# A change to a kernel

A Trainium2 kernel in raw Bass. Each change is traced through the code before it is run; then its result is given, and at the end why.

## The inputs

From the reference program:

~~~python
D_MODEL = 1024
BATCH = 1
SEQ = 512
DEPTH = 2
N_MIXERS = 3
POOL_WINDOWS = (2, 4, 8, 16)
POOL_GROUPS = len(POOL_WINDOWS)
POOL_GROUP_DIM = D_MODEL // POOL_GROUPS
SGU_CHUNK = 128
SGU_WIDTH = D_MODEL
SGU_HEAD_DIM = 128
SGU_HEADS = SGU_WIDTH // SGU_HEAD_DIM
MLA_HEADS = 16
MLA_Q_LORA = 256
MLA_KV_LORA = 128
MLA_NOPE = 128
MLA_ROPE = 64
MLA_V = 128
ROPE_THETA = 10000.0
Q_BLOCK = 128
D_FF = 4 * D_MODEL
RMS_EPS = 1e-6
LN_EPS = 1e-5
MAX_POS_OFFSET = 4096
N_POOL_LAYERS = len(range(0, DEPTH, N_MIXERS))
N_SGU_LAYERS = len(range(1, DEPTH, N_MIXERS))
N_MLA_LAYERS = len(range(2, DEPTH, N_MIXERS))
DEPTH_2 = 1
HEAD_DIM = 64
D_ATTN = D_MODEL // 2
D_RWKV = D_MODEL - D_ATTN
N_Q_HEADS = D_ATTN // HEAD_DIM
N_KV_HEADS = max(1, N_Q_HEADS // 4)
Q_PER_KV = N_Q_HEADS // N_KV_HEADS
D_KV = N_KV_HEADS * HEAD_DIM
WINDOW = 128
BLOCK = 128
N_BUCKETS = 32
MAX_DISTANCE = 128
N_RWKV_HEADS = D_RWKV // HEAD_DIM
LORA_DECAY = 64
LORA_ICLR = 64
LORA_GATE = 128
def setup_inputs(seed=0):
    out = dict(first_inputs(seed))
    for name, value in second_inputs(seed + 1).items():
        if name != "x":
            out[name + "_2"] = value
    return out
def setup_inputs(seed=0):
    import zlib
    import numpy as np
    out = dict(_drawn_inputs(seed))
    spreads = {}
    factors = {'sgu_ln_g': 2.818,
     'sgu_ln_b': 8.0,
     'norm_mix_post_2': 3.461,
     'norm_ffn_pre_2': 3.413,
     'norm_ffn_post_2': 4.987,
     'sinks_2': 8.0,
     'ln_x_g_2': 4.145,
     'ln_x_b_2': 4.465,
     'conv_b_2': 3.446}
    for name, (base, spread) in spreads.items():
        noise = np.random.default_rng([zlib.crc32(name.encode()), seed]).standard_normal(out[name].shape)
        drawn = base * np.exp(spread * noise) if base else spread * noise
        out[name] = __import__('jax').numpy.asarray(drawn.astype(out[name].dtype))
    for name, factor in factors.items():
        out[name] = (out[name] * factor).astype(out[name].dtype)
    return out
~~~

## The kernel

This version passes the check below. Parts that the changes do not touch are left out, as marked.

~~~python
import math
from contextlib import ExitStack
import numpy as np
import concourse.bass as bass
from concourse import mybir
F32 = mybir.dt.float32
FR = mybir.dt.float32r
ACT = mybir.ActivationFunctionType
ALU = mybir.AluOpType
AX = mybir.AxisListType.X
P = 128
D = 1024
# ... lines 13 to 57 left out
    at = np.arange(P + 16)[None, :]
# ... lines 59 to 74 left out
SLABS = {"mlp0": 0, "sgu_in": 41, "sgu_out": 49, "mlp1": 53, "proj": 94, "w_out": 104, "ffn": 108}
N_SLABS = 168
GROUPS = {"mlp0": 0, "sgu_in": 10, "sgu_out": 14, "mlp1": 16, "proj": 26, "w_out": 31, "ffn": 33}
# ... lines 78 to 114 left out
    earlier = [r for r in range(s) if raw_slot(r) == raw_slot(s)]
# ... lines 116 to 123 left out
    return sum(count for (q, j), count in ADA1_UNITS.items() if stage_slab("mlp0", q, j) <= s)
# ... lines 125 to 135 left out
    count = {"act": 0, "dve": 0}
# ... lines 137 to 165 left out
WIDE_EMPTIED = [(WIDE_EMPTIER[name], sum(WIDE_EMPTIER[n] == WIDE_EMPTIER[name] for n, _ in WIDE[:x + 1]))
                for x, (name, _) in enumerate(WIDE)]
ADA_ORDER = (2, 0, 3, 1, 4, 5, 6, 8, 7, 9, 10, 11)
ADA_SLOT = (0, 1, 2, 3, 0, 2, 1, 3, 0, 2, 1, 3)
ADA1_LOADS = 24
ADA_SUMMED = (4,) * 4 + (1,) * 6 + (8,) * 2
ADA_STEPS = [m + (1 < m < 8) for m in ADA_SUMMED]
# ... lines 173 to 185 stand in the diff
MILESTONE = {name: n + 1 for names in MILESTONES.values() for n, name in enumerate(names)}
MILESTONE_OF = {name: engine for engine, names in MILESTONES.items() for name in names}
class Sems:
    def __init__(self, nc):
        self.nc, self.handles = nc, {}
    def __call__(self, name):
        if name in MILESTONE_OF:
            name = f"{MILESTONE_OF[name]}_milestone"
# ... lines 194 to 199 stand in the diff
    def on(self, ins):
        ins.then_inc(self.sem, 1)
        self.n += 1
        return self.n
class Quartered:
    def __init__(self, place, tmp, stage, between=None, raw_more=None):
# ... lines 206 to 228 left out
class Places:
    def __init__(self, nc):
        def keep(name, shape, dt=F32):
            return nc.alloc_sbuf_tensor(name, shape, dt)
        self.xT = keep("xT", [P, DT, T])
# ... lines 234 to 237 left out
        self.gain = keep("gain", [P, 48])
        self.rstd_diag = keep("rstd_diag", [P, 4, P])
        self.rstd_rows = keep("rstd_rows", [P, 4])
        self.scale_rows = keep("scale_rows", [P, 2, 4])
        self.tmp = keep("tmp", [P, 2, T])
        self.sink = keep("sink", [P, 8])
        self.c_act = keep("c_act", [P, DT])
        self.mean_ones = keep("mean_ones", [P, P])
        self.ones = keep("ones", [P, P])
        self.eps = keep("eps", [P, 3])
# ... lines 248 to 250 left out
        self.bank = nc.alloc_psum_tensor("bank", [P, 8, 512], F32)
        def stage(to, side=None):
# ... lines 253 to 263 left out
        ring = rings(0)
# ... lines 265 to 284 left out
        self.h_hi = place("h_hi", [P, DT, T], FR)
        self.h_lo = place("h_lo", [P, DT, T], FR)
# ... lines 287 to 296 left out
        self.sq_c = place("sq_c", [P, 4, T])
# ... lines 298 to 302 left out
        self.g_hi = place("g_hi", [P, DT, T], FR)
        self.g_lo = place("g_lo", [P, DT, T], FR)
# ... lines 305 to 316 left out
        self.scale = place("scale", [P, T])
# ... lines 318 to 339 left out
        self.bias = place_brief("bias", [P, 8, 256])
# ... lines 341 to 357 left out
        self.rows = place_s("rows", [P, 2, 3, 2, 2, 64])
# ... lines 359 to 377 left out
        w_hi = place("w_hi1", [P, 2, 4, 512], FR)
# ... lines 379 to 387 left out
        ring = rings(2)
# ... lines 389 to 393 left out
        self.conv = place("conv", [P, 2, T])
        s.close()
# ... lines 396 to 401 stand in the diff
        self.x_rows2 = self.xT[:, :, :].rearrange("p (n k) t -> p n (k t)", n=4)
        self.post_g, self.pre_g = (self.bT[:, 2 * q:2 * q + 2].rearrange("p i t -> p (i t)") for q in range(2))
        self.first_rstd = self.rstd_diag[:, :, :].rearrange("p j t -> p (j t)")
    def ring(self, s):
        hi, lo = self.rings[0 if s < SLABS["w_out"] else 1 if s < SLABS["ffn"] else 2]
        slot = s % 2 if s < SLABS["w_out"] else (s - SLABS["w_out"]) % 2
        return hi[slot], lo[slot]
# ... lines 409 to 422 left out
    def modv(self, layer, part, k):
        a = 54 * layer + 8 * part + k
        return self.mod[:, a:a + 1]
LAST_APART = (NORM_MIX1, NORM_MLP1)
LAST_ORDER = ((0, 0), (0, 1), (0, 2), (0, 3), (1, 2), (1, 3), (1, 0), (1, 1))
def additions(norm):
    return 6 if norm in LAST_APART else 7
def added(norm, k):
    return "dve_added", sum(additions(n) for n in ADDED_ON_DVE[:ADDED_ON_DVE.index(norm)]) + k
# ... lines 432 to 516 left out
        slot, place, before = raw_slot(s), m.raw_place(s), raw_before(s)
        if s in (4, 5):
            sy.wait_ge(sem("normed_lo"), 8)
            sy.wait_ge(sem("x_moved"), 16)
        elif slot >= 2 and s == SLABS["mlp1"] + slot:
            sy.wait_ge(sem("slab_used"), SLABS["mlp1"])
# ... lines 523 to 525 left out
            sy.wait_ge(sem("hi_made"), before + 1)
            sy.wait_ge(sem("lo_made"), before + 1)
# ... lines 528 to 547 left out
            sy.wait_ge(sem("hi_made"), stage_slab("mlp0", 3, 0))
            sy.wait_ge(sem("lo_made"), stage_slab("mlp0", 3, 0))
# ... lines 550 to 558 left out
def tensor_program(te, t, m, sem):
    bank, ident, ones = m.bank, m.ident, m.ones
    halves = [slice(0, 64), slice(64, 128)]
    def in_halves(out, stationary, moving, start, stop):
        for rr in halves:
            mm = te.matmul(out[rr], stationary[:, rr], moving, start=start, stop=stop, skip_group_check=True)
        return mm
    def emptied(group, n):
        engine, count = EMPTIED[group][n]
        te.wait_ge(sem(f"{engine}_emptied"), count)
    def slab(s, group, hi, lo, first, last, before_k=None, before_n=None, weights_stationary=True, k_outer=False, after_n=None, before_tile=None, after_k=None, b=0):
        w_hi, w_lo = m.ring(s)
        te.wait_ge(sem("hi_made"), s + 1)
        te.wait_ge(sem("lo_made"), s + 1)
        order = [(n, k) for k in range(4) for n in range(4)] if k_outer else [(n, k) for n in range(4) for k in range(4)]
        for n, k in order:
# ... lines 575 to 581 left out
            if weights_stationary:
                three = ((w_hi[:, k, tile], hi[:, k]), (w_hi[:, k, tile], lo[:, k]),
                         (w_lo[:, k, tile], hi[:, k]))
            else:
                three = ((hi[:, k, tile], w_hi[:, k]), (hi[:, k, tile], w_lo[:, k]),
# ... lines 587 to 593 stand in the diff
                after_n(n)
            if after_k and n == 3 and k < 3:
                after_k(k)
        mm.then_inc(sem("slab_used"), 1)
    def product(stage, q, name, block, b, before, start=True):
        s = product_slab(stage, q, name)
        st, slot = m.quartered[stage], BLOCK_SLOT[block.partition("_")[0]]
        w_hi, w_lo = m.ring(s)
        te.wait_ge(sem("hi_made"), s + 1)
        te.wait_ge(sem("lo_made"), s + 1)
        te.wait_ge(sem("block_hi"), block_count(stage, q, block))
        te.wait_ge(sem("block_lo"), block_count(stage, q, block))
        for n in range(2):
            before(n)
            tile = slice(P * n, P * n + P)
            for k in range(4):
                hi, lo = st.hi[:, slot, k, tile], st.lo[:, slot, k, tile]
                for j, (x, w) in enumerate(((hi, w_hi), (hi, w_lo), (lo, w_hi))):
                    mm = te.matmul(bank[:, b + n], x, w[:, k], start=start and k == 0 and j == 0, stop=k == 3 and j == 2,
                                   skip_group_check=True)
            if n == 0 and (stage, q, name) == ("ffn", 3, "a22"):
                mm.then_inc(sem("tile_full"), 1)
        mm.then_inc(sem("slab_used"), 1)
    def products(stage, q, last_group):
        def updated(q, name):
            def before(n):
# ... lines 620 to 633 left out
    def keep_busy(s, times, b=6):
        w_hi = m.ring(s)[0]
        te.wait_ge(sem("hi_made"), s + 1)
        for _ in range(times):
            te.matmul(bank[:, b], w_hi[:, 0, 0:P], w_hi[:, 0], start=True, stop=True)
    def norm_mean(norm, squares):
        name, count = added(norm, additions(norm))
        te.wait_ge(sem(name), count)
        apart = norm in LAST_APART
        for j in range(4):
            mm = in_halves(bank[:, 4, j:j + 1], squares[:, 3, P * j:P * j + P], m.mean_ones[:, 0:1], j == 0, not apart)
        if apart:
            te.wait_ge(sem("squared"), 8 * norm + 8)
            for j in range(4):
                mm = in_halves(bank[:, 4, j:j + 1], squares[:, 0, P * j:P * j + P], m.mean_ones[:, 0:1], False, True)
        mm.then_inc(sem("meaned"), 1)
    def norm_spread(norm):
        te.wait_ge(sem("diag_made"), norm + 1)
# ... lines 652 to 659 stand in the diff
        mm = te.transpose(bank[:, 7, P * j:P * j + P], m.vec_rows[:, j], ident)
    mm.then_inc(sem("vec_turned"), 1)
    te.wait_ge(sem("bands_in"), 16)
    te.wait_ge(sem("set_up"), MILESTONE["set_up"])
    te.matmul(bank[:, 4, 0:64].rearrange("p (g t) -> p g t", g=4), ones[:, :], m.bands[:, 0, :, 0:16],
              start=True, stop=True).then_inc(sem("band_summed"), 1)
# ... lines 666 to 678 left out
    def ada_rows(i):
        slot = ADA_SLOT[i]
        if i == 0:
            te.wait_ge(sem("silu_made"), MILESTONE["silu_made"])
# ... lines 683 to 686 left out
        for k in range(first, 8):
            strip = slice(32 * (k % 4), 32 * (k % 4) + 32)
            mm = te.matmul(bank[strip, 6 + i % 2], m.c_wide[:, k], m.ada_ring[:, slot, k], start=k < first + 4, stop=k >= 4,
                           skip_group_check=True)
# ... lines 691 to 741 left out
    te.wait_ge(sem("rel_masked"), MILESTONE["rel_masked"])
    te.wait_ge(sem("band_sums_copied"), MILESTONE["band_sums_copied"])
    te.matmul(bank[0:8, 4, 0:384], m.rel[:, :], m.buckets[:, :], start=True, stop=True).then_inc(sem("looked_up"), 1)
# ... lines 745 to 753 left out
    te.wait_ge(sem("table_made"), MILESTONE["table_made"])
# ... lines 755 to 758 left out
    mm.then_inc(sem("meaned"), 1)
# ... lines 760 to 769 left out
    def mlp(layer, norm):
# ... lines 771 to 782 left out
        for q in range(4):
            for g in range(2):
                group, s = g0 + 2 * q + g, stage_slab(stage, q, 2 * g)
                starting = layer == 0 and q + g == 0
                for k in range(2):
                    def before_n(n):
# ... lines 789 to 794 left out
                    def before_k(kk):
                        normed(norm, 4 * k + kk)
                    def after_n(n):
                        if q == plain and g == 0:
                            for o in turned.get((k, n), ()):
                                rows_back(layer, o)
# ... lines 801 to 808 stand in the diff
            if q < plain:
                products(stage, q, g0 + 2 * q + 1)
        for g in range(2):
            group, s = g0 + 8 + g, stage_slab(stage, plain, 4 + 2 * g)
            for k in range(2):
                def before_n(n):
                    emptied(group - 1, n)
                def before_k(kk):
                    te.wait_ge(sem("u_hi_made"), 8 * layer + 4 * k + kk + 1)
                    te.wait_ge(sem("u_lo_made"), 8 * layer + 4 * k + kk + 1)
                def after_n(n):
# ... lines 820 to 843 left out
    def two_slabs(name, g, hi, lo, before_k=None, weights_stationary=True, k_outer=False, beside=None):
        group, s = GROUPS[name] + g, SLABS[name] + 2 * g
        for k in range(2):
            def before_n(n):
                emptied(group - 1, n)
            def wait_k(kk):
                before_k(4 * k + kk)
            def after_n(n):
                if beside:
                    beside(k, n)
            slab(s + k, group, hi[:, 4 * k:4 * k + 4], lo[:, 4 * k:4 * k + 4], k == 0, k == 1,
                 wait_k if before_k else None, before_n, weights_stationary, k_outer and k == 0, after_n)
            after_n(3)
# ... lines 857 to 863 stand in the diff
            for q in range(2):
                mm = te.matmul(bank[:, 6 + q], ones[0:1, :], m.bs_row[0:1, 512 * q:512 * q + 512], start=True, stop=True)
            mm.then_inc(sem("bs_spread"), 1)
        elif (k, n) == (1, 1):
            te.wait_ge(sem("ws_masked"), MILESTONE["ws_masked"])
            te.wait_ge(sem("bs_copied"), MILESTONE["bs_copied"])
            for q in range(2):
                mm = te.matmul(bank[:, 6 + q], ones[:, :], m.wsT[:, 4 * q:4 * q + 4].rearrange("p h t -> p (h t)"), start=True, stop=True)
            mm.then_inc(sem("ws_summed"), 1)
# ... lines 873 to 891 left out
    two_slabs("sgu_in", 2, m.h_hi, m.h_lo)
    two_slabs("sgu_in", 3, m.h_hi, m.h_lo, beside=first_heads)
    ada1_sum(ADA1_LOADS)
# ... lines 895 to 906 stand in the diff
        te.wait_ge(sem("second_added"), 7)
        for j in range(4):
            mm = in_halves(bank[:, 4, 4 + j:5 + j], m.first_rstd[:, P * j:P * j + P], m.mean_ones[:, 0:1], True, True)
        mm.then_inc(sem("second_meaned"), 1)
    def scale_spread():
        te.wait_ge(sem("scale_diag"), MILESTONE["scale_diag"])
        te.matmul(m.rstd_bank, ones[:, :], m.first_rstd, start=True, stop=True).then_inc(sem("scale_spread"), 1)
    def first_spread():
        te.wait_ge(sem("scale_copied"), MILESTONE["scale_copied"])
# ... lines 916 to 921 left out
        te.wait_ge(sem("first_copied"), MILESTONE["first_copied"])
        for i in range(4):
            mm = te.matmul(bank[:, 4 + i], m.lora[0:64, P * i:P * i + P], m.zT[0:64, 0], start=True, stop=True)
        mm.then_inc(sem("decay_full"), 1)
    def rates():
        te.wait_ge(sem("decay_copied"), MILESTONE["decay_copied"])
        for i in range(4):
            mm = te.matmul(bank[:, 4 + i], m.lora[64:128, P * i:P * i + P], m.zT[64:128, 0], start=True, stop=True)
        mm.then_inc(sem("rates_full"), 1)
    def key_norms():
        te.wait_ge(sem("keys_squared"), MILESTONE["keys_squared"])
        te.wait_ge(sem("rates_copied"), MILESTONE["rates_copied"])
# ... lines 934 to 939 left out
        te.wait_ge(sem("key_norms_spread"), MILESTONE["key_norms_spread"])
# ... lines 941 to 959 left out
        group, s = GROUPS["proj"] + place, SLABS["proj"] + 2 * place
# ... lines 961 to 1018 left out
        tok = slice(P * j, P * j + P)
# ... lines 1020 to 1026 left out
        tok = slice(P * j, P * j + P)
# ... lines 1028 to 1072 left out
        b, at = s_at[c]
# ... lines 1074 to 1109 left out
        b, at = s_at[c]
        te.wait_ge(sem("pt_made"), u + 1)
        before = 2 * u if c else 2 * (u - 2) + 1
# ... lines 1113 to 1206 left out
        group, s = GROUPS["w_out"] + g, SLABS["w_out"] + 2 * g
# ... lines 1208 to 1231 left out
        w_hi, w_lo = m.ring(s)
        te.wait_ge(sem("hi_made"), s + 1)
        te.wait_ge(sem("lo_made"), s + 1)
# ... lines 1235 to 1248 left out
        mm.then_inc(sem("slab_used"), 1)
# ... lines 1250 to 1268 left out
def scalar_program(se, t, m, sem):
    bank = m.bank
# ... lines 1271 to 1276 left out
    def split_to(until):
        for s in range(made["slabs"], min(until + 1, N_SLABS)):
            stage, q, product = product_of(s)
            if product in ("s1", "s3"):
                se.wait_ge(sem("raw_added"), 64 * quarter(stage, q) + (32 if product == "s1" else 64))
            elif product in SUMMED_HERE:
                se.wait_ge(sem("sum_made"), 2 * quarter(stage, q) + (1 if product == "s2" else 2))
            else:
                se.wait_ge(sem(f"raw_in{raw_slot(s)}"), 32 * raw_loads(s))
            if s >= 2:
                se.wait_ge(sem("slab_used"), s - 1)
            se.activation(m.ring(s)[0], m.raw_place(s), ACT.Copy).then_inc(sem("hi_made"), 1)
            made["slabs"] = s + 1
    def emptied(group, n):
        engine, count = EMPTIED[group][n]
        se.wait_ge(sem(f"{engine}_emptied"), count)
    def full(last_slab, group, n):
        if n < 3:
            se.wait_ge(sem("tile_full"), 3 * group + n + 1)
        else:
            se.wait_ge(sem("slab_used"), last_slab + 1)
    def square(norm, k, src, squares):
        if k >= 4:
            name, count = added(norm, k - 3)
            se.wait_ge(sem(name), count)
        place = squares[:, (k - 1) % 3] if k else squares[:, 3]
        se.activation(place, src, ACT.Square).then_inc(sem("squared"), 1)
    def root(norm):
        se.wait_ge(sem("meaned"), norm + 1)
# ... lines 1306 to 1312 stand in the diff
                ins = se.activation(hi[:, k], m.tmp[:, k % 2], ACT.Copy)
            ins.then_inc(sem("normed_hi"), 1)
    se.dma_start(m.bands[:, :, :, :].rearrange("p b g t -> p (b g t)"), t["bands"]).then_inc(sem("bands_in"), 16)
    se.wait_ge(sem("vec_ready"), MILESTONE["vec_ready"])
    se.activation(m.c_act[:, :], m.vec[:, VEC_AT["c"]:VEC_AT["c"] + 8], ACT.Silu)
    se.activation(m.c_wide[:, :, 0], m.vec[:, VEC_AT["c"]:VEC_AT["c"] + 8], ACT.Silu).then_inc(sem("silu_made"), 1)
    se.wait_ge(sem("set_up"), MILESTONE["set_up"])
# ... lines 1320 to 1324 left out
    se.activation(m.x_ms[:, :], m.x_ms[:, :], ACT.Sqrt, scale=1.0 / D, bias=m.eps[:, 0:1]).then_inc(sem("x_rooted"), 1)
# ... lines 1326 to 1328 left out
    se.wait_ge(sem("band_summed"), MILESTONE["band_summed"])
    se.activation(m.band_sums[:, :, :].rearrange("p g t -> p (g t)"), bank[:, 4, 0:64], ACT.Copy).then_inc(sem("band_sums_copied"), 1)
# ... lines 1331 to 1335 left out
            se.wait_ge(sem("looked_up"), MILESTONE["looked_up"])
            se.activation(m.table[:, :], bank[0:8, 4, 0:384], ACT.Copy).then_inc(sem("table_made"), 1)
# ... lines 1338 to 1348 left out
            se.wait_ge(sem("slab_used"), product_slab(stage, q, {"t3": "s1", "t4": "a11"}[name]) + 1)
        elif q:
            se.wait_ge(sem("slab_used"), product_slab(stage, q - 1, "a22") + 1)
# ... lines 1352 to 1365 left out
    def mlp(layer, norm, next_norm, h_shift):
        stage = f"mlp{layer}"
        s0, g0, st = SLABS[stage], GROUPS[stage], m.quartered[stage]
# ... lines 1369 to 1379 stand in the diff
                s, group = stage_slab(stage, q, 2 * g), g0 + 2 * q + g
                def relu(n):
                    full(s + 1, group, n)
# ... lines 1383 to 1385 left out
                def squared(n):
# ... lines 1387 to 1391 left out
                        se.wait_ge(sem("slab_used"), product_slab(stage, q - 1, "a22") + 1)
# ... lines 1393 to 1456 left out
        se.activation(m.pooled[:, k], m.xT[:, k], ACT.Square).then_inc(sem("squared"), 1)
# ... lines 1458 to 1467 left out
        s, group = SLABS["sgu_in"] + 2 * g, GROUPS["sgu_in"] + g
        split_to(s + 1)
        if g == 1:
            se.wait_ge(sem("bs_spread"), MILESTONE["bs_spread"])
# ... lines 1472 to 1485 left out
    for g in range(2):
        s = SLABS["sgu_out"] + 2 * g
        for k in range(2):
            split_to(s + k + 1)
            if g and k == 0:
# ... lines 1491 to 1499 stand in the diff
    root(NORM_FINAL)
    se.wait_ge(sem("second_mean_scaled"), MILESTONE["second_mean_scaled"])
    se.activation(m.scale_rows[:, 1], m.scale_rows[:, 1], ACT.Sqrt, bias=m.eps[:, 0:1]).then_inc(sem("second_rooted"), 1)
    split_to(SLABS["proj"] + 2)
    se.wait_ge(sem("scale_spread"), MILESTONE["scale_spread"])
# ... lines 1505 to 1517 left out
    def keys_squared():
# ... lines 1519 to 1535 left out
    def empty(place, tiles):
        s, group = SLABS["proj"] + 2 * place, GROUPS["proj"] + place
        for n in tiles:
# ... lines 1539 to 1541 left out
            if place == 0:
                emptied(GROUPS["proj"], n)
                se.activation(dest[o], m.bT[:, n], ACT.Copy, scale=m.one_less[:, o - 6:o - 5]).then_inc(sem("shift_started"), 1)
            elif o < 6:
                se.activation(dest[o], bank[:, b], ACT.Copy, scale=0.125 if o < 4 else 1.0).then_inc(sem("act_emptied"), 1)
            else:
# ... lines 1548 to 1554 stand in the diff
    first = SLABS["proj"]
    for n in range(4):
        normed_hi((n,))
# ... lines 1558 to 1787 left out
def vector_program(ve, t, m, sem):
# ... lines 1789 to 1796 left out
    def split_to(until):
        for s in range(made["slabs"], min(until + 1, N_SLABS)):
            ve.wait_ge(sem("hi_made"), s + 1)
            hi, lo = m.ring(s)
            ve.tensor_tensor(lo, m.raw_place(s), hi.bitcast(F32), ALU.subtract).then_inc(sem("lo_made"), 1)
            made["slabs"] = s + 1
    def full(last_slab, group, n):
        if n < 3:
            ve.wait_ge(sem("tile_full"), 3 * group + n + 1)
        else:
            ve.wait_ge(sem("slab_used"), last_slab + 1)
    def emptied(group, n):
        engine, count = EMPTIED[group][n]
        ve.wait_ge(sem(f"{engine}_emptied"), count)
    def inverse_and_diagonal(norm):
        ve.wait_ge(sem("rooted"), norm + 1)
        n = own.on(ve.reciprocal(m.rstd_rows[:, :], m.rstd_rows[:, :]))
        ve.wait_ge(own.sem, n)
        ve.tensor_tensor(m.rstd_diag[:, :, :], ident.unsqueeze(1).broadcast_to([P, 4, P]),
                         m.rstd_rows[:, :].unsqueeze(2).broadcast_to([P, 4, P]), ALU.mult).then_inc(sem("diag_made"), 1)
    def add_square(norm, k, squares):
        before = 8 * norm + k + 1
        ve.wait_ge(sem("squared"), before)
        if k > 1:
            name, count = added(norm, k - 1)
# ... lines 1822 to 1828 stand in the diff
                ve.wait_ge(sem("normed_hi"), at + k - 1)
                ve.wait_ge(sem("normed_lo"), at + k - 1)
            ve.scalar_tensor_tensor(out=m.tmp[:, k % 2], in0=src[:, k], scalar=gain(k), in1=m.rstd_bank,
                                    op0=ALU.mult, op1=ALU.mult).then_inc(sem("scaled"), 1)
        scale(ks[0])
        for k in ks:
            if k + 1 in ks:
                scale(k + 1)
            ve.wait_ge(sem("scaled"), at + k + 1)
            ve.wait_ge(sem("normed_hi"), at + k + 1)
            if shift:
                ins = ve.scalar_tensor_tensor(out=lo[:, k], in0=m.tmp[:, k % 2], scalar=shift(k), in1=hi[:, k].bitcast(F32),
                                              op0=ALU.add, op1=ALU.subtract)
            else:
                ins = ve.tensor_tensor(lo[:, k], m.tmp[:, k % 2], hi[:, k].bitcast(F32), ALU.subtract)
            ins.then_inc(sem("normed_lo"), 1)
# ... lines 1845 to 2039 left out
    def mlp(layer, norm, next_norm, first_norm):
# ... lines 2041 to 2095 left out
        for g in range(2):
# ... lines 2097 to 2108 left out
            for n in range(4):
# ... lines 2110 to 2115 left out
                elif g and n:
                    add_square(next_norm, o - 1, sq)
        if layer:
            for o in range(4, 8):
# ... lines 2120 to 2128 stand in the diff
                                op0=ALU.mult, op1=ALU.subtract).then_inc(sem("gained_lo"), 1)
    def add_second_square(o):
        ve.wait_ge(sem("second_squared"), o + 1)
# ... lines 2132 to 2222 left out
    for g in range(2):
        s, group = SLABS["sgu_out"] + 2 * g, GROUPS["sgu_out"] + g
        for k in range(2):
            split_to(s + k + 1)
# ... lines 2227 to 2239 stand in the diff
    ve.wait_ge(sem("rooted"), NORM_FINAL + 1)
    n = own.on(ve.reciprocal(first_rows, m.rstd_rows[:, :]))
# ... lines 2242 to 2256 left out
    at = VEC_AT["rwkv_shift_mix_2"]
    ve.tensor_scalar(m.one_less[:, 0:14], m.vec[:, at:at + 14], -1.0, 1.0, ALU.mult, ALU.add).then_inc(sem("mix_complement"), 1)
    at = VEC_AT["k_a_2"]
# ... lines 2260 to 2262 left out
    def shift(place, tiles):
        for n in tiles:
            o, b = PROJ_TILES[place][n], 4 * (place == 4) + n
            if o >= 6:
                shifted["n"] += 1
                ve.wait_ge(sem("shift_started"), shifted["n"])
                ve.scalar_tensor_tensor(out=dest[o][:, 1:], in0=bank[:, b, 0:T - 1], scalar=m.col("rwkv_shift_mix_2", o - 6),
                                        in1=dest[o][:, 1:], op0=ALU.mult, op1=ALU.add).then_inc(sem("dve_emptied"), 1)
# ... lines 2271 to 2313 left out
    def r_decayed():
        for i in range(4):
            ve.wait_ge(sem("dve_emptied"), EMPTIED[GROUPS["proj"] + 3][i][1])
            ins = ve.tensor_tensor(m.rT[:, i], m.rT[:, i], m.cum[:, i], ALU.mult)
        ins.then_inc(sem("r_decayed"), 1)
    def inverses(high, low):
# ... lines 2320 to 2322 left out
        for r in range(high, low - 1, -1):
# ... lines 2324 to 2329 left out
            ins = ve.tensor_tensor(m.y[:, 0:r, r:32], m.y[:, 0:r, r:32], part, ALU.subtract)
# ... lines 2331 to 2335 left out
    def scaled_out(n):
        full(first + 1, GROUPS["proj"], n)
        ve.tensor_tensor(m.bT[:, n], bank[:, n], m.scale[:, :], ALU.mult).then_inc(sem("dve_emptied"), 1)
    def first_shift(n):
        o = PROJ_TILES[0][n]
        ve.wait_ge(sem("shift_started"), n + 1)
# ... lines 2342 to 2348 stand in the diff
            ve.wait_ge(sem("normed_lo"), at_scaled + k - 1)
        ve.scalar_tensor_tensor(out=m.tmp[:, k % 2], in0=m.xT[:, k], scalar=m.gain[:, 40 + k:41 + k], in1=m.scale[:, :],
                                op0=ALU.mult, op1=ALU.mult).then_inc(sem("scaled"), 1)
    def normed_lo(k):
        ve.wait_ge(sem("scaled"), at_scaled + k + 1)
# ... lines 2354 to 2713 left out
def gpsimd_program(ge, t, m, sem):
# ... lines 2715 to 2757 left out
    for q in range(QUARTERS["mlp1"]):
        add("mlp1", q, "s1", 1, 1)
        add("mlp1", q, "s3", 1, 0)
# ... lines 2761 to 2768 stand in the diff
    for part in range(2):
        gg = slice(16 * part, 16 * part + 16)
# ... lines 2771 to 2779 left out
    def unit_scaled(u):
# ... lines 2781 to 2786 left out
        for q, src in enumerate((m.kkT, m.bT)):
            ins = ge.tensor_tensor(m.kend[:, q].rearrange("p i (c s) -> p i c s", c=2),
# ... lines 2789 to 2871 left out
~~~

## The check

Each version is built for the chip and then run in the instruction-level simulator with its race detector on. The run must end, and the outputs must be finite and agree with the reference within bounds. A version can fail by a data race, a semaphore race, a deadlock, NaN or inf, wrong values, a read of memory that it has not written, or a refusal by the build. The simulator fills memory that was never written with NaN and refuses most reads of bytes that still belong to an earlier tile.

## Change 1, to the kernel above

~~~diff
--- before.py
+++ after.py
@@ -173,13 +173,13 @@
 NORM_MLP0, NORM_MIX1, NORM_MLP1, NORM_FINAL = range(4)
 ADDED_ON_DVE = (NORM_MIX1, NORM_MLP1, NORM_FINAL)
 NORM_PROJ = "proj"
-NORMED = {NORM_MLP0: 0, NORM_MIX1: 1, NORM_MLP1: 2, NORM_PROJ: 3}
+NORM_AT = {NORM_MLP0: 0, NORM_MIX1: 8, NORM_MLP1: 16, NORM_PROJ: 28}
 MILESTONES = {
-    "pe": ("vec_turned", "band_summed", "looked_up", "ws_turned", "bs_spread", "ws_summed", "second_meaned", "scale_spread", "decay_full", "rates_full",
+    "pe": ("vec_turned", "band_summed", "looked_up", "ws_turned", "bs_spread", "ws_summed", "half_full0", "half_full1", "half_full2", "half_full3", "half_meaned", "half_spread", "second_meaned", "scale_spread", "decay_full", "rates_full",
             "key_norms_full", "key_norms_turned"),
-    "act": ("silu_made", "x_rooted", "band_sums_copied", "table_made", "bs_copied", "v_rooted", "second_rooted", "scale_copied", "first_copied", "decay_copied", "rates_copied", "keys_squared",
+    "act": ("silu_made", "x_rooted", "band_sums_copied", "table_made", "bs_copied", "v_rooted", "half_squared4", "half_squared5", "half_squared6", "half_squared7", "half_rooted", "half_copied", "rest_copied", "second_rooted", "scale_copied", "first_copied", "decay_copied", "rates_copied", "keys_squared",
             "key_norms_rooted"),
-    "dve": ("rel_masked", "set_up", "vec_ready", "mix_gain0", "mix_gain1", "pool_gain0", "pool_gain1", "low_gain", "high_gain", "ws_masked", "second_mean_scaled", "scale_diag", "keys_scaled", "key_norms_spread", "kk_normed",
+    "dve": ("rel_masked", "set_up", "vec_ready", "mix_gain0", "mix_gain1", "pool_gain0", "pool_gain1", "low_gain", "high_gain", "ws_masked", "half_mixed4", "half_mixed5", "half_added4", "half_mixed6", "half_added5", "half_mixed7", "half_added6", "half_diag", "second_mean_scaled", "scale_diag", "keys_scaled", "key_norms_spread", "kk_normed",
             "a_decayed", "k_scaled", "r_decayed", "inverted", "state_cleared", "post_half", "last_half"),
     "pool": ("y_zeroed", "y_cleared", "xt_cleared", "half_set"),
 }
@@ -194,6 +194,8 @@
         if name not in self.handles:
             self.handles[name] = self.nc.alloc_semaphore(name)
         return self.handles[name]
+def reached(engine, sem, name):
+    engine.wait_ge(sem(name), MILESTONE[name])
 class Tally:
     def __init__(self, sem):
         self.sem, self.n = sem, 0
@@ -396,6 +398,7 @@
         self.last_g = self.tmp[:, :, :].rearrange("p a t -> p (a t)")
         self.ident = self.cst("ident")
         self.rstd_bank = self.bank[:, 5]
+        self.rstd_copy = self.rstd_diag[:, :, :].rearrange("p j t -> p (j t)")
         self.rT = self.ar[:, :, 1]
         self.kk = self.ar[:, :, 0]
         self.x_before = [a[:, 2 * q:2 * q + 2].rearrange("p i t -> p (i t)") for a in (self.kkT, self.vvT) for q in range(2)]
@@ -587,7 +590,7 @@
                          (lo[:, k, tile], w_hi[:, k]))
             for j, (x, y) in enumerate(three):
                 mm = te.matmul(bank[:, b + n], x, y, start=first and k == 0 and j == 0, stop=last and k == 3 and j == 2,
-                               skip_group_check=s == SLABS["ffn"] + 1)
+                               skip_group_check=s in (SLABS["mlp1"] + 1, SLABS["ffn"] + 1))
             if last and k == 3 and n < 3:
                 mm.then_inc(sem("tile_full"), 1)
             if after_n and k == 3 and n < 3:
@@ -652,8 +655,9 @@
         te.matmul(m.rstd_bank, ones[:, :], m.rstd_diag[:, :, :].rearrange("p j t -> p (j t)"),
                   start=True, stop=True).then_inc(sem("spread"), 1)
     def normed(norm, k):
-        te.wait_ge(sem("normed_hi"), 8 * NORMED[norm] + k + 1)
-        te.wait_ge(sem("normed_lo"), 8 * NORMED[norm] + k + 1)
+        at = NORM_AT[norm] + (4 if norm == NORM_MLP1 else 0)
+        te.wait_ge(sem("normed_hi"), at + k + 1)
+        te.wait_ge(sem("normed_lo"), at + k + 1)
     te.wait_ge(sem("ident_in"), 16)
     te.wait_ge(sem("vec_in"), 16)
     for j in range(4):
@@ -801,8 +805,11 @@
                     def after_k(kk):
                         if k == 0:
                             (lambda: ada_rows(8), lambda: (ada_sums(8), ada_rows(9)), lambda: ada_sums(9))[kk]()
+                    if layer and q + g + k == 0:
+                        mlp1_by_halves()
+                        continue
                     slab(s + k, group, m.h_hi[:, 4 * k:4 * k + 4], m.h_lo[:, 4 * k:4 * k + 4], k == 0, k == 1,
-                         before_k if q + g == 0 else None, before_n, k_outer=starting, after_n=after_n,
+                         before_k if q + g == 0 else None, before_n, k_outer=starting or layer == 1 and q + g == 0, after_n=after_n,
                          after_k=after_k if starting else None)
                     after_n(3)
                     slab_done(s + k)
@@ -857,7 +864,7 @@
     def spatial_weights(k, n):
         if (k, n) == (0, 3):
             te.wait_ge(sem("ws_in"), 32)
-            te.wait_ge(sem("scaled"), 8 * NORMED[NORM_MIX1] + 8)
+            te.wait_ge(sem("scaled"), NORM_AT[NORM_MIX1] + 8)
             for hh in range(DT):
                 mm = te.transpose(bank[:, 4 + hh // 4, P * (hh % 4):P * (hh % 4) + P], m.ws[:, hh], ident)
             mm.then_inc(sem("ws_turned"), 1)
@@ -895,12 +902,88 @@
     mix_head(4)
     mix_head(5)
     two_slabs("sgu_out", 0, m.g_hi, m.g_lo, gated, beside=last_heads)
-    two_slabs("sgu_out", 1, m.g_hi, m.g_lo)
-    keep_busy(SLABS["mlp1"], 8)
-    norm_mean(NORM_MLP1, m.sq_c)
-    keep_busy(SLABS["mlp1"], 6)
-    norm_spread(NORM_MLP1)
-    keep_busy(SLABS["mlp1"], 14)
+    def half_mean(h):
+        tokens = range(2 * h, 2 * h + 2)
+        to = bank[:, 4 if h else 0]
+        if h:
+            name, count = added(NORM_MLP1, additions(NORM_MLP1))
+            te.wait_ge(sem(name), count)
+        else:
+            reached(te, sem, "half_added6")
+        for j in tokens:
+            in_halves(to[:, j:j + 1], m.sq_c[:, 3, P * j:P * j + P], m.mean_ones[:, 0:1], j == 2 * h, False)
+        if h:
+            te.wait_ge(sem("squared"), 8 * NORM_MLP1 + 8)
+        else:
+            reached(te, sem, "half_squared7")
+        for j in tokens:
+            mm = in_halves(to[:, j:j + 1], m.sq_c[:, 0, P * j:P * j + P], m.mean_ones[:, 0:1], False, True)
+        mm.then_inc(sem("meaned" if h else "half_meaned"), 1)
+    def half_spread(h):
+        if h:
+            te.wait_ge(sem("diag_made"), NORM_MLP1 + 1)
+            to = bank[:, 5, 256:512]
+        else:
+            reached(te, sem, "half_diag")
+            to = bank[:, 1, 0:256]
+        te.matmul(to, ones[:, :], m.rstd_diag[:, 2 * h:2 * h + 2].rearrange("p j t -> p (j t)"),
+                  start=True, stop=True).then_inc(sem("spread" if h else "half_spread"), 1)
+    def sgu_out_by_halves():
+        group, s = GROUPS["sgu_out"] + 1, SLABS["sgu_out"] + 2
+        w_hi, w_lo = m.ring(s)
+        te.wait_ge(sem("hi_made"), s + 1)
+        te.wait_ge(sem("lo_made"), s + 1)
+        for h in range(2):
+            tok = slice(256 * h, 256 * h + 256)
+            for n in range(4):
+                tile = slice(P * n, P * n + P)
+                for k in range(4):
+                    for j, (a, b) in enumerate(((w_hi, m.g_hi), (w_hi, m.g_lo), (w_lo, m.g_hi))):
+                        mm = te.matmul(bank[:, 4 + n, tok], a[:, k, tile], b[:, k, tok], start=h == 0 and k == 0 and j == 0, stop=False,
+                                       skip_group_check=True)
+        mm.then_inc(sem("slab_used"), 1)
+        w_hi, w_lo = m.ring(s + 1)
+        te.wait_ge(sem("hi_made"), s + 2)
+        te.wait_ge(sem("lo_made"), s + 2)
+        for h in range(2):
+            tok = slice(256 * h, 256 * h + 256)
+            for n in range(4):
+                tile = slice(P * n, P * n + P)
+                for k in range(4):
+                    for j, (a, b) in enumerate(((w_hi, m.g_hi), (w_hi, m.g_lo), (w_lo, m.g_hi))):
+                        mm = te.matmul(bank[:, 4 + n, tok], a[:, k, tile], b[:, 4 + k, tok], start=False, stop=k == 3 and j == 2,
+                                       skip_group_check=True)
+                    if k == 3 and h == 0:
+                        mm.then_inc(sem(f"half_full{n}"), 1)
+                    elif k == 3 and n < 3:
+                        mm.then_inc(sem("tile_full"), 1)
+                    if (h, n, k) == (1, 0, 3):
+                        half_mean(0)
+                    elif (h, n, k) == (1, 2, 1):
+                        half_spread(0)
+        mm.then_inc(sem("slab_used"), 1)
+    def mlp1_by_halves():
+        s, at = SLABS["mlp1"], NORM_AT[NORM_MLP1]
+        w_hi, w_lo = m.ring(s)
+        te.wait_ge(sem("hi_made"), s + 1)
+        te.wait_ge(sem("lo_made"), s + 1)
+        reached(te, sem, "half_copied")
+        for h in range(2):
+            tok = slice(256 * h, 256 * h + 256)
+            for k in range(4):
+                te.wait_ge(sem("normed_hi"), at + 4 * h + k + 1)
+                te.wait_ge(sem("normed_lo"), at + 4 * h + k + 1)
+                for n in range(4):
+                    tile = slice(P * n, P * n + P)
+                    for j, (a, b) in enumerate(((w_hi, m.h_hi), (w_hi, m.h_lo), (w_lo, m.h_hi))):
+                        mm = te.matmul(bank[:, n, tok], a[:, k, tile], b[:, k, tok], start=h == 0 and k == 0 and j == 0, stop=False,
+                                       skip_group_check=True)
+                if (h, k) == (0, 0):
+                    half_mean(1)
+                elif (h, k) == (0, 1):
+                    half_spread(1)
+        mm.then_inc(sem("slab_used"), 1)
+    sgu_out_by_halves()
     mlp(1, NORM_MLP1)
     def two_means():
         norm_mean(NORM_FINAL, m.quartered["mlp1"].squares)
@@ -1306,7 +1389,7 @@
         se.activation(m.rstd_rows[:, :], bank[:, 4, 0:4], ACT.Sqrt, bias=m.eps[:, 0:1]).then_inc(sem("rooted"), 1)
     def normalise_hi(norm, hi, shift=None, ks=range(DT)):
         for k in ks:
-            se.wait_ge(sem("scaled"), 8 * NORMED[norm] + k + 1)
+            se.wait_ge(sem("scaled"), NORM_AT[norm] + k + 1)
             if shift:
                 ins = se.activation(hi[:, k], m.tmp[:, k % 2], ACT.Identity, bias=shift(k))
             else:
@@ -1369,11 +1452,13 @@
         sq, plain = st.squares, QUARTERS[stage]
         if layer == 0:
             split_to(0)
-        root(norm)
-        normalise_hi(norm, m.h_hi, h_shift, range(4))
         if layer == 0:
+            root(norm)
+            normalise_hi(norm, m.h_hi, h_shift, range(4))
             split_to(1)
-        normalise_hi(norm, m.h_hi, h_shift, range(4, 8))
+            normalise_hi(norm, m.h_hi, h_shift, range(4, 8))
+        else:
+            second_norm(norm, h_shift)
         split_to(s0 + 1)
         for q in range(4):
             for g in range(2):
@@ -1491,9 +1576,57 @@
                 for o in range(4):
                     emptied(GROUPS["sgu_out"], o)
                     square(NORM_MLP1, o, m.xT[:, o], m.sq_c)
-    for o in range(4, 8):
-        emptied(GROUPS["sgu_out"] + 1, o - 4)
-        square(NORM_MLP1, o, m.xT[:, o], m.sq_c)
+    def second_norm(norm, shift):
+        at, tokens = NORM_AT[norm], (slice(0, 256), slice(256, 512))
+        def half_square(h, k):
+            if h:
+                emptied(GROUPS["sgu_out"] + 1, k - 4)
+            else:
+                reached(se, sem, f"half_mixed{k}")
+            if h == 0 and k == 7:
+                reached(se, sem, "half_added4")
+            else:
+                name, count = added(norm, k - 3)
+                se.wait_ge(sem(name), count)
+            se.activation(m.sq_c[:, (k - 1) % 3, tokens[h]], m.xT[:, k, tokens[h]], ACT.Square).then_inc(
+                sem("squared" if h else f"half_squared{k}"), 1)
+        def half_root(h):
+            if h:
+                se.wait_ge(sem("meaned"), norm + 1)
+            else:
+                reached(se, sem, "half_meaned")
+            se.activation(m.rstd_rows[:, 2 * h:2 * h + 2], bank[:, 4 if h else 0, 2 * h:2 * h + 2], ACT.Sqrt,
+                          bias=m.eps[:, 0:1]).then_inc(sem("rooted" if h else "half_rooted"), 1)
+        def half_copy(h):
+            if h:
+                se.wait_ge(sem("spread"), norm + 1)
+            else:
+                reached(se, sem, "half_spread")
+            se.activation(m.rstd_copy[:, tokens[h]], bank[:, 5 if h else 1, tokens[h]], ACT.Copy).then_inc(
+                sem("rest_copied" if h else "half_copied"), 1)
+        def half_hi(h, k):
+            se.wait_ge(sem("scaled"), at + 4 * h + k + 1)
+            se.activation(m.h_hi[:, k, tokens[h]], m.tmp[:, k % 2, tokens[h]], ACT.Identity, bias=shift(k)).then_inc(sem("normed_hi"), 1)
+        for k in range(4, 8):
+            half_square(0, k)
+        half_root(0)
+        half_square(1, 4)
+        half_square(1, 5)
+        half_copy(0)
+        half_hi(0, 0)
+        half_square(1, 6)
+        half_hi(0, 1)
+        half_square(1, 7)
+        half_root(1)
+        half_hi(0, 2)
+        half_hi(0, 3)
+        half_copy(1)
+        for k in range(4):
+            half_hi(1, k)
+        split_to(SLABS["mlp1"] + 1)
+        for k in range(4, 8):
+            se.wait_ge(sem("scaled"), at + 4 + k + 1)
+            se.activation(m.h_hi[:, k], m.tmp[:, k % 2], ACT.Identity, bias=shift(k)).then_inc(sem("normed_hi"), 1)
     mlp(1, NORM_MLP1, NORM_FINAL, lambda k: m.modv(1, 3, k))
     split_to(SLABS["proj"] + 1)
     se.wait_ge(sem("second_meaned"), MILESTONE["second_meaned"])
@@ -1548,7 +1681,7 @@
                 se.activation(dest[o], bank[:, b], ACT.Copy, scale=m.one_less[:, o - 6:o - 5]).then_inc(sem("shift_started"), 1)
     def normed_hi(ks):
         for k in ks:
-            se.wait_ge(sem("scaled"), 8 * NORMED[NORM_PROJ] + k + 1)
+            se.wait_ge(sem("scaled"), NORM_AT[NORM_PROJ] + k + 1)
             if k % 4 == 0:
                 se.wait_ge(sem("slab_used"), first + k // 4 + 1)
             se.activation(m.h_hi[:, k], m.tmp[:, k % 2], ACT.Copy).then_inc(sem("normed_hi"), 1)
@@ -1822,7 +1955,7 @@
             ve.wait_ge(sem(name), count)
         ve.tensor_tensor(squares[:, 3], squares[:, 3], squares[:, (k - 1) % 3], ALU.add).then_inc(sem("dve_added"), 1)
     def normalise_lo(norm, src, lo, hi, gain, shift=None, ks=range(DT)):
-        at = 8 * NORMED[norm]
+        at = NORM_AT[norm]
         ve.wait_ge(sem("spread"), norm + 1)
         def scale(k):
             if k >= 2:
@@ -2120,9 +2253,105 @@
                 add_square(next_norm, o, sq)
                 add_second_square(o)
     def second_norm():
+        norm, at, tokens = NORM_MLP1, NORM_AT[NORM_MLP1], (slice(0, 256), slice(256, 512))
+        def half_mixed(h, o):
+            if h:
+                full(SLABS["sgu_out"] + 3, GROUPS["sgu_out"] + 1, o - 4)
+            else:
+                reached(ve, sem, f"half_full{o - 4}")
+            ve.scalar_tensor_tensor(out=m.xT[:, o, tokens[h]], in0=bank[:, o, tokens[h]], scalar=m.modv(1, 2, o), in1=m.xT[:, o, tokens[h]],
+                                    op0=ALU.mult, op1=ALU.add).then_inc(sem("dve_emptied" if h else f"half_mixed{o}"), 1)
+        def half_added(h, k):
+            if h:
+                ve.wait_ge(sem("squared"), 8 * norm + k + 1)
+                name, count = added(norm, k - 1)
+                ve.wait_ge(sem(name), count)
+            else:
+                reached(ve, sem, f"half_squared{k}")
+                name, count = added(norm, 3)
+                ve.wait_ge(sem(name), count)
+                if k > 4:
+                    reached(ve, sem, f"half_added{k - 1}")
+            ve.tensor_tensor(m.sq_c[:, 3, tokens[h]], m.sq_c[:, 3, tokens[h]], m.sq_c[:, (k - 1) % 3, tokens[h]], ALU.add).then_inc(
+                sem("dve_added" if h else f"half_added{k}"), 1)
+        def half_inverse(h):
+            if h:
+                ve.wait_ge(sem("rooted"), norm + 1)
+            else:
+                reached(ve, sem, "half_rooted")
+            rows = m.rstd_rows[:, 2 * h:2 * h + 2]
+            n = own.on(ve.reciprocal(rows, rows))
+            ve.wait_ge(own.sem, n)
+            ve.tensor_tensor(m.rstd_diag[:, 2 * h:2 * h + 2], ident.unsqueeze(1).broadcast_to([P, 2, P]),
+                             rows.unsqueeze(2).broadcast_to([P, 2, P]), ALU.mult).then_inc(sem("diag_made" if h else "half_diag"), 1)
+        def half_scale(h, k):
+            if k >= 2:
+                ve.wait_ge(sem("normed_hi"), at + 4 * h + k - 1)
+                ve.wait_ge(sem("normed_lo"), at + 4 * h + k - 1)
+            if k:
+                reached(ve, sem, "rest_copied" if h else "half_copied")
+                by = m.rstd_copy[:, tokens[h]]
+            elif h:
+                ve.wait_ge(sem("spread"), norm + 1)
+                by = bank[:, 5, tokens[h]]
+            else:
+                reached(ve, sem, "half_spread")
+                by = bank[:, 1, tokens[h]]
+            ve.scalar_tensor_tensor(out=m.tmp[:, k % 2, tokens[h]], in0=m.xT[:, k, tokens[h]], scalar=m.gain[:, 24 + k:25 + k], in1=by,
+                                    op0=ALU.mult, op1=ALU.mult).then_inc(sem("scaled"), 1)
+        def half_lo(h, k):
+            ve.wait_ge(sem("scaled"), at + 4 * h + k + 1)
+            ve.wait_ge(sem("normed_hi"), at + 4 * h + k + 1)
+            ve.scalar_tensor_tensor(out=m.h_lo[:, k, tokens[h]], in0=m.tmp[:, k % 2, tokens[h]], scalar=m.modv(1, 3, k),
+                                    in1=m.h_hi[:, k, tokens[h]].bitcast(F32), op0=ALU.add, op1=ALU.subtract).then_inc(sem("normed_lo"), 1)
+        def scale(k):
+            before = at + (8 if k < 6 else 4 + k - 1)
+            ve.wait_ge(sem("normed_hi"), before)
+            ve.wait_ge(sem("normed_lo"), before)
+            ve.scalar_tensor_tensor(out=m.tmp[:, k % 2], in0=m.xT[:, k], scalar=m.gain[:, 24 + k:25 + k], in1=m.rstd_copy,
+                                    op0=ALU.mult, op1=ALU.mult).then_inc(sem("scaled"), 1)
         ve.wait_ge(sem("gain_made"), 2)
-        inverse_and_diagonal(NORM_MLP1)
-        normalise_lo(NORM_MLP1, m.xT, m.h_lo, m.h_hi, lambda k: m.gain[:, 24 + k:25 + k], lambda k: m.modv(1, 3, k))
+        half_mixed(0, 4)
+        half_mixed(0, 5)
+        half_added(0, 4)
+        half_mixed(0, 6)
+        half_added(0, 5)
+        half_mixed(0, 7)
+        half_added(0, 6)
+        half_mixed(1, 4)
+        half_inverse(0)
+        half_mixed(1, 5)
+        half_added(1, 4)
+        half_scale(0, 0)
+        half_mixed(1, 6)
+        half_scale(0, 1)
+        half_lo(0, 0)
+        half_added(1, 5)
+        half_mixed(1, 7)
+        half_lo(0, 1)
+        half_added(1, 6)
+        half_scale(0, 2)
+        half_inverse(1)
+        half_lo(0, 2)
+        half_scale(0, 3)
+        half_lo(0, 3)
+        half_scale(1, 0)
+        half_scale(1, 1)
+        half_lo(1, 0)
+        half_scale(1, 2)
+        half_lo(1, 1)
+        half_scale(1, 3)
+        half_lo(1, 2)
+        half_lo(1, 3)
+        split_to(SLABS["mlp1"] + 1)
+        scale(4)
+        for k in range(4, 8):
+            if k < 7:
+                scale(k + 1)
+            ve.wait_ge(sem("scaled"), at + 4 + k + 1)
+            ve.wait_ge(sem("normed_hi"), at + 4 + k + 1)
+            ve.scalar_tensor_tensor(out=m.h_lo[:, k], in0=m.tmp[:, k % 2], scalar=m.modv(1, 3, k), in1=m.h_hi[:, k].bitcast(F32),
+                                    op0=ALU.add, op1=ALU.subtract).then_inc(sem("normed_lo"), 1)
     def gained_lo(o):
         ve.wait_ge(sem("gained_hi"), o + 1)
         ve.scalar_tensor_tensor(out=m.h_lo[:, o], in0=m.xT[:, o], scalar=m.gain[:, 40 + o:41 + o], in1=m.h_hi[:, o].bitcast(F32),
@@ -2227,13 +2456,10 @@
             if g and k == 0:
                 for o in range(1, 4):
                     add_square(NORM_MLP1, o, m.sq_c)
-        for n in range(4):
-            o = 4 * g + n
+        for n in range(4 if g == 0 else 0):
             full(s + 1, group, n)
-            ve.scalar_tensor_tensor(out=m.xT[:, o], in0=bank[:, n], scalar=m.modv(1, 2, o), in1=m.xT[:, o],
+            ve.scalar_tensor_tensor(out=m.xT[:, n], in0=bank[:, n], scalar=m.modv(1, 2, n), in1=m.xT[:, n],
                                     op0=ALU.mult, op1=ALU.add).then_inc(sem("dve_emptied"), 1)
-            if g and n:
-                add_square(NORM_MLP1, o - 1, m.sq_c)
     mlp(1, NORM_MLP1, NORM_FINAL, second_norm)
     split_to(SLABS["proj"] + 1)
     first_rows, rows = m.scale_rows[:, 0], m.scale_rows[:, 1]
@@ -2342,7 +2568,7 @@
         shifted["n"] += 1
         ve.scalar_tensor_tensor(out=dest[o][:, 1:], in0=m.bT[:, n, 0:T - 1], scalar=m.col("rwkv_shift_mix_2", o - 6),
                                 in1=dest[o][:, 1:], op0=ALU.mult, op1=ALU.add).then_inc(sem("first_shifted"), 1)
-    at_scaled = 8 * NORMED[NORM_PROJ]
+    at_scaled = NORM_AT[NORM_PROJ]
     def normed_scaled(k):
         if k >= 2:
             ve.wait_ge(sem("normed_hi"), at_scaled + k - 1)
@@ -2761,8 +2987,8 @@
     ge.wait_ge(sem("slab_used"), SLABS["proj"])
     ge.dma_start(m.lora[0:64, :], t["w_decay_up_2"]).then_inc(sem("lora_in"), 16)
     ge.dma_start(m.lora[64:128, :], t["w_iclr_up_2"]).then_inc(sem("lora_in"), 16)
-    ge.wait_ge(sem("normed_lo"), 8 * NORMED[NORM_PROJ] + 8)
-    ge.wait_ge(sem("normed_hi"), 8 * NORMED[NORM_PROJ] + 8)
+    ge.wait_ge(sem("normed_lo"), NORM_AT[NORM_PROJ] + 8)
+    ge.wait_ge(sem("normed_hi"), NORM_AT[NORM_PROJ] + 8)
     ge.dma_start(m.tmp[:, 1], t["w_gate_up_2"]).then_inc(sem("gate_in"), 16)
     ge.wait_ge(sem("exps_made"), 2)
     ge.tensor_copy(m.pc[:, :, :], m.cum[:, :, :].rearrange("p i (c s) -> p i c s", s=64)[:, :, :, 63]).then_inc(sem("decayed"), 1)
~~~

### Trace

1. Hunks in order.
- Constants: `NORMED` becomes `NORM_AT` (0, 8, 16, 28); new `half_*` and `rest_copied` milestones.
- `reached` helper; `rstd_copy` aliases `rstd_diag`.
- `slab`: `skip_group_check` also for slab 54.
- `normed`: offset 4 for `NORM_MLP1`.
- PE `mlp`: slab 53 goes to `mlp1_by_halves`; slab 54 runs `k_outer`.
- `spatial_weights`, `normalise_hi`, `normed_hi`, `normalise_lo`, `at_scaled`, GpSimd: renamed counts.
- PE: `half_mean` (banks 0, 4), `half_spread` (banks 1, 5), `sgu_out_by_halves` (banks 4 to 7), `mlp1_by_halves` (banks 0 to 3); `keep_busy`, `norm_mean`, `norm_spread` calls removed.
- ACT: `second_norm` replaces squares, `root`, `normalise_hi`.
- DVE: new `second_norm`; `sgu_out` evacuation kept for g = 0 only.

2. Counts. `NORM_MLP1` makes 4+4+4 = 12 increments of `scaled`, `normed_hi`, `normed_lo`: 16+12 = 28, equal to `NORM_AT[NORM_PROJ]`. Slab 54 calls `normed(norm, 4+kk)`: 20+4+kk+1 = 25 to 28, the full-width k = 4 to 7. `squared`: 4 full plus 4 half = 8, ending at 24. `dve_added`: 3 plus `half_added(1, 4..6)` = 6 = `additions`. `dve_emptied` 4, `tile_full` 3, `slab_used` 51→53→54, `meaned`, `rooted`, `diag_made`, `spread` one each. All but those of `scaled`, `normed_hi` and `normed_lo` agree with the old totals.

3. Milestone order. PE issues half_full0 to 3, half_meaned, half_spread. ACT issues half_squared4 to 7, half_rooted, half_copied, rest_copied. DVE issues mixed4, mixed5, added4, mixed6, added5, mixed7, added6, diag. Each sequence matches its list. The Trainium skill, page "PSUM — Partial Sum Buffer", gives strict FIFO queues for ScalarE and VectorE and in-order completion of matmuls, so each count names one instruction.

4. Deadlock? `half_mean(0)` follows tile (1,0) and needs `half_added6` and `half_squared7`, which depend on half_full0 to 3 and on earlier work. `half_spread(0)` needs `half_diag`; DVE first runs `half_mixed(1, 4)`, whose `tile_full` came at (1,0,3). ACT `half_copy(0)` follows `half_square(1, 5)`, needing `half_mixed(1, 5)` (tile (1,1), issued before the spread) and `half_added(0..)`-free `added(norm, 2)`. `half_mean(1)` needs `half_added(1, 6)` and squared 24; DVE reaches it after `half_lo(0, 1)`, needing only `half_hi(0, 1)`. `half_spread(1)` at (0,1) needs `half_inverse(1)`, which follows `half_scale(0, 2)` (normed 17, done). PE's k = 2 then needs `half_hi(0, 2)`, after `half_root(1)`, already met. No cycle appears.

5. Written-bits in banks 4 to 7. `start` at h = 0, k = 0, j = 0 clears each bank's bits; h = 1 columns overwrite at first write and then accumulate. Slab 52 accumulates on both halves. No other `start` touches banks 4 to 7 until `half_mean(1)`. Banks 0 to 3 in `mlp1_by_halves` follow the same pattern, and `half_mean(1)`/`half_spread(1)` target banks 4 and 5. `half_mean` starts once per 64-partition half at `j == 2 * h`; the second column overwrites, the second pass adds. Sums are right.

6. Who last used banks 4 to 7? `sgu_out_by_halves` has no `emptied` wait and no `gated` wait. `g_hi`/`g_lo` were all waited on in `two_slabs("sgu_out", 0, ..., gated, ...)`. `mix_head`, `last_heads` and `gated` are left out, so their banks cannot be read off; the gated outputs being complete is what the printed lines give.

7. PE against DVE in one bank. `half_mixed(0, 4)` reads `bank[:, 4, 0:256]` after half_full0, while PE runs h = 0, n = 1 to 3 in banks 5 to 7. PE then writes `bank[:, 4, 256:512]` at (h=1, n=0) of slab 52. Is there a wait before it? The loop has none: the only waits are `hi_made`/`lo_made` at s+2 at the top, and `half_added6` comes after tile (1,0), at `(h, n, k) == (1, 0, 3)`. So the DVE read of bank 4 columns 0:256 and the twelve PE writes to bank 4 columns 256:512 are unordered. Both span all 128 partitions. The same skill page states that two engines in one bank and quadrant collide even on disjoint columns, raising an error, and that guards go by bank, not by address. In nominal timing the read comes 36 matmuls earlier, but no semaphore orders it; the read also queues behind `gain_made` and earlier DVE work. This is a bank conflict nothing closes.

8. Banks 5 to 7 of h = 1. PE waits `half_added6` before tile (1,1); on DVE that follows `half_mixed(0, 7)`, so the reads of banks 5, 6, 7 at h = 0 precede those writes. Only bank 4 stays open.

9. Bank 1. After `half_spread`, ACT `half_copy(0)` reads `bank[:, 1, 0:256]` and DVE `half_scale(0, 0)` reads the same bytes (k = 0, h = 0), both waiting only on `half_spread`. Two readers on different engines in one bank collide by the same rule. Bank 5 repeats it: `half_copy(1)` and `half_scale(1, 0)` both wait only on `spread` ≥ 3. Whether read against read is flagged by the detector, the Trainium skill does not say.

10. PE overwriting bank 1 in `mlp1_by_halves`: `half_copied` orders ACT's read; `normed_lo` ≥ 17 orders DVE's `half_scale(0, 0)`. Bank 0: `half_root(0)` precedes `half_copy(0)` on ACT. `half_mean(0)` into bank 0: `half_squared7` follows ACT's `emptied(sgu_out, o)` waits. Bank 4 for `half_mean(1)`: `added(norm, 6)` follows `half_mixed(1, 4..7)` on DVE. These hold.

11. `rstd_copy` over `rstd_diag`. `half_copy(0)` writes columns 0:256 (j = 0, 1) after the spread matmul read them; `half_inverse(1)` writes j = 2, 3; `half_copy(1)` follows `spread`. `scale(4)` reads all 512 columns after `rest_copied` was met in `half_scale(1, 1)`. Ordered.

12. `sq_c` slots. `half_square(0, 4)` slot 0 waits add 1; k = 5 slot 1 add 2; k = 6 slot 2 add 3; k = 7 slot 0 waits `half_added4`. For h = 1, k = 7 waits `added(norm, 4)` = `half_added(1, 4)`, the reader of slot 0. `half_added(1, 4)` waits `added(norm, 3)`. `tmp`: `half_scale(0, 2)` waits 17, `half_scale(1, 2)` 21, `scale(4)` 24, `scale(6)` 16+9 = 25, the readers of k = 4. First writes of `tmp` and `h_hi` follow the `sgu_out` chain up to `half_spread`. Operands: at most one PSUM input per DVE instruction, outputs fp32 or float32r.

13. Weighing. Counts, bits and SBUF slots close, and no cycle was found. The first open access is in slab 52: PE writes to bank 4 columns 256:512 with no wait on `half_mixed4`, present in every schedule as a missing edge. The two-reader pairs on banks 1 and 5 come later. A detector that works by byte range, or only on actual overlap in time, would see disjoint columns and let the run pass with right values. The forecast is a PSUM bank conflict reported as a data race, with a pass as the main alternative.

Verdict before the run: it fails with a data race (chance of passing: 42 in 100).

### Result

The version failed with a data race.

~~~text
PsumBankConflict: PSUM bank conflict (core 0): PE WRITE(bank) and the earlier DVE READ(bank) both use PSUM bank 4, partitions 0-31, and nothing orders them: the earlier instruction is DVE instruction #537 and engine PE is only synchronized with DVE instructions through #532.
Prior Instruction I-12871 : DVE TensorScalarPtr wait:S[pe_milestone]>=7 out=[dt.float32@xT_set+2048:[[4096, 128], [1, 256]]] in=[dt.float32@bank_set+2048:[[4096, 128], [1, 256]], dt.float32@mod_set+74:[[102, 128], [1, 1]], dt.float32@xT_set+2048:[[4096, 128], [1, 256]]] op0=AluOpType.mult reverse0=False op1=AluOpType.add reverse1=False apply_transpose=False is_tensor_scalar_addr=False is_scalar_tensor_tensor=True is_tensor_tensor_scan=False negate_second_output=False  update:S[dve_milestone]++1
Current Instruction I-3016 :  PE Matmult out=[dt.float32@bank_set+2304:[[4096, 128], [1, 256]]] in=[dt.float32r@g_hi_set+2304:[[4096, 128], [1, 256]], dt.float32r@w_hi0_set:[[4096, 128], [1, 128]]] start_tensor_calc=False stop_tensor_calc=False tile_size=(128, 128) tile_position=(0, 0) 
~~~

## Trying a fix

Step 7 found this: PE I-3016 writes bank 4 in slab 52's second half, DVE #537 is `half_mixed(0, 4)`, and PE knows DVE only through #532. PE must wait for `half_mixed4`. Step 9's two-reader pairs on banks 1 and 5 are mended too.

~~~diff
--- before.py
+++ after.py
@@ -948,4 +948,6 @@
         for h in range(2):
             tok = slice(256 * h, 256 * h + 256)
+            if h:
+                reached(te, sem, "half_mixed4")
             for n in range(4):
                 tile = slice(P * n, P * n + P)
@@ -2289,13 +2291,6 @@
                 ve.wait_ge(sem("normed_hi"), at + 4 * h + k - 1)
                 ve.wait_ge(sem("normed_lo"), at + 4 * h + k - 1)
-            if k:
-                reached(ve, sem, "rest_copied" if h else "half_copied")
-                by = m.rstd_copy[:, tokens[h]]
-            elif h:
-                ve.wait_ge(sem("spread"), norm + 1)
-                by = bank[:, 5, tokens[h]]
-            else:
-                reached(ve, sem, "half_spread")
-                by = bank[:, 1, tokens[h]]
+            reached(ve, sem, "rest_copied" if h else "half_copied")
+            by = m.rstd_copy[:, tokens[h]]
             ve.scalar_tensor_tensor(out=m.tmp[:, k % 2, tokens[h]], in0=m.xT[:, k, tokens[h]], scalar=m.gain[:, 24 + k:25 + k], in1=by,
                                     op0=ALU.mult, op1=ALU.mult).then_inc(sem("scaled"), 1)
~~~

The wait puts PE's write after DVE's bank 4 read; `half_added6` already covers banks 5 to 7. The read needs only `half_full0` and `gain_made`, so the wait adds no printed cycle. `half_scale` now waits for ACT's copies, whose inputs DVE has issued earlier, and leaves banks 1 and 5 to ACT. No increment changes. The remaining risk is a later fault resting on left-out lines of `mlp`, such as `slab_done`, which the first slab skips. Chance of passing: 80 in 100.

The patched version passed the check.

The pass confirms that the wait on `half_mixed4` cures the bank 4 fault and that the whole patch completes; the patched version was not run on a chip. The wait adds no more order than needed. "The read needs only `half_full0` and `gain_made`" is false: it also queues behind earlier DVE work. The `half_scale` hunk, not tested alone, gives up DVE's reads of the spread in PSUM beside ACT's copy.

## Why change 1 failed

The Trainium skill, page "PSUM — Partial Sum Buffer", decides it: accesses by two engines to one bank and quadrant must be ordered, even on disjoint columns. Before the change, DVE read a tile after `full`, with its bank complete, and the next group's tiles waited on `emptied`. On a chip, by that page, an actual overlap raises `PSUM_COLLISION` and can return wrong reads; 36 matmuls of slack are no guard.

The trace in hindsight. Step 7 decided it: it named the exact pair, and its 12 writes and 36 intervening matmuls recount correctly. Step 10 named the wrong guard for `half_mean(0)` into bank 0: its first matmuls there are issued after `half_added6` and before the wait on `half_squared7`. The order still holds, because `half_added6` follows DVE's reads of bank 0 for g = 0. The result settles step 13's doubt for a write against a read: the detector goes by bank and missing order, not by byte range or overlap in time. Step 9's read-against-read pairs on banks 1 and 5 are a real hazard by the page's rule, which counts reads against reads. The first run stopped before them and the patched version has DVE read the copy instead, so whether the detector flags them stays open. Step 6 rested on the left-out `gated`, `mix_head` and `last_heads`.

To carry over. When an accumulation is split into column halves of one PSUM bank so that another engine can read the first half early, check that the next matmul into that bank after the one that releases the read is ordered after the read by a semaphore. Matmuls into the second half issued before the release, as in slab 51 here, are already ordered before the read. Disjoint columns of one bank and quadrant give no protection.
